# A change to a kernel

A Trainium2 kernel in raw Bass. Each change is traced through the code before it is run; then its result is given, and at the end why.

## The inputs

From the reference program:

~~~python
D_MODEL = 1024
BATCH = 1
SEQ = 1024
DEPTH = 1
CHUNK = 64
RET_HEADS = 8
RET_DQK = 64
RET_DV = 128
SB_HEADS = 8
SB_DH = 64
SB_BLOCK = 128
D_FF = 4 * D_MODEL
ROPE_BASE = 10000.0
EPS = 1e-6
RET_QK = RET_HEADS * RET_DQK
RET_V = RET_HEADS * RET_DV
SB_W = SB_HEADS * SB_DH
IN_SPLITS = (RET_QK, RET_QK, RET_V, RET_V, SB_W, SB_W, SB_W, D_MODEL, D_MODEL)
D_IN = 2 * RET_QK + 2 * RET_V + 3 * SB_W + 2 * D_MODEL
kernel_name = "hybrid_retention_stickbreaking_block"
_drawn_inputs = setup_inputs
def setup_inputs(seed: int = 0) -> dict:
    key = jax.random.key(seed)
    ks = jax.random.split(key, 18)
    nrm = jax.random.normal
    f32 = jnp.float32
    x = nrm(ks[0], (BATCH, SEQ, D_MODEL), f32)
    c = nrm(ks[1], (BATCH, D_MODEL), f32)
    offset = jax.random.randint(ks[2], (BATCH, 1), 0, 256, dtype=jnp.int32) * CHUNK
    positions = (offset + jnp.arange(SEQ, dtype=jnp.int32)[None, :]).astype(jnp.int32)
    ada_w = nrm(ks[3], (DEPTH, D_MODEL, 6 * D_MODEL), f32) * D_MODEL ** -0.5
    ada_b = 0.01 * nrm(ks[4], (DEPTH, 6 * D_MODEL), f32)
    pre_mix_g = 1.0 + 0.02 * nrm(ks[5], (DEPTH, D_MODEL), f32)
    post_mix_g = 1.0 + 0.02 * nrm(ks[6], (DEPTH, D_MODEL), f32)
    pre_ffn_g = 1.0 + 0.02 * nrm(ks[7], (DEPTH, D_MODEL), f32)
    post_ffn_g = 1.0 + 0.02 * nrm(ks[8], (DEPTH, D_MODEL), f32)
    w_in = nrm(ks[9], (DEPTH, D_MODEL, D_IN), f32) * D_MODEL ** -0.5
    ret_gn_g = 1.0 + 0.02 * nrm(ks[10], (DEPTH, RET_V), f32)
    w_ret_branch = nrm(ks[11], (DEPTH, RET_V, D_MODEL), f32) * RET_V ** -0.5
    w_sb_branch = nrm(ks[12], (DEPTH, SB_W, D_MODEL), f32) * SB_W ** -0.5
    w_out = nrm(ks[13], (DEPTH, D_MODEL, D_MODEL), f32) * D_MODEL ** -0.5
    w_ff1 = nrm(ks[14], (DEPTH, D_MODEL, D_FF), f32) * D_MODEL ** -0.5
    w_ff2 = nrm(ks[15], (DEPTH, D_FF, D_MODEL), f32) * D_FF ** -0.5
    return {"x": x, "c": c, "positions": positions, "ada_w": ada_w, "ada_b": ada_b,
            "pre_mix_g": pre_mix_g, "post_mix_g": post_mix_g, "pre_ffn_g": pre_ffn_g,
            "post_ffn_g": post_ffn_g, "w_in": w_in, "ret_gn_g": ret_gn_g,
            "w_ret_branch": w_ret_branch, "w_sb_branch": w_sb_branch, "w_out": w_out,
            "w_ff1": w_ff1, "w_ff2": w_ff2}
def setup_inputs(seed=0):
    import zlib
    import numpy as np
    out = dict(_drawn_inputs(seed))
    spreads = {}
    factors = {'ada_b': 3.199,
     'pre_mix_g': 3.441,
     'post_mix_g': 4.805,
     'pre_ffn_g': 53.121,
     'post_ffn_g': 81.11,
     'ret_gn_g': 60.729}
    for name, (base, spread) in spreads.items():
        noise = np.random.default_rng([zlib.crc32(name.encode()), seed]).standard_normal(out[name].shape)
        drawn = base * np.exp(spread * noise) if base else spread * noise
        out[name] = __import__('jax').numpy.asarray(drawn.astype(out[name].dtype))
    for name, factor in factors.items():
        out[name] = (out[name] * factor).astype(out[name].dtype)
    return out
~~~

## The kernel

This version passes the check below. Parts that the changes do not touch are left out, as marked.

~~~python
import math
from contextlib import ExitStack
import numpy as np
import concourse.bass as bass
from concourse import mybir
P = 128
D = 1024
S = 1024
T = S // P
KC = D // P
HALF = 512
CHUNK = 64
# ... lines 13 to 22 left out
OUT_G, OUT_TILES = 8, 4
FF_G, FF_TILES = 8, 36
FF_UNITS, FF_PRODS, FF_EVS = 11, 7, 32
# ... lines 26 to 36 left out
TL_OUT = TL_MERGE + MERGE_G * MERGE_TILES
TL_FF = TL_OUT + OUT_G * OUT_TILES
EA_STICK = 16
EA_GATE = EA_STICK + 16 * STICK_G
EA_RET = EA_GATE + 8 * GATE_G
EA_MERGE = EA_RET + 8 * RET_G
EA_OUT = EA_MERGE + 4 * MERGE_G
EA_FF = EA_OUT + OUT_TILES * OUT_G
EV_GATE = 0
EV_RET = EV_GATE + 8 * GATE_G
# ... lines 47 to 57 left out
MIX = [(c, slice(0, S)) for c in range(6)] + [(c, slice(th * HALF, (th + 1) * HALF)) for th in range(2) for c in (6, 7)]
# ... lines 59 to 79 left out
ADA_RING = 3
# ... lines 81 to 94 left out
        self.eng, self.sem, self.n, self.add = eng, sem, 0, None
# ... lines 96 to 100 left out
        self.add, self.first, self.per = it * per, self.n, per
    def leave(self, turns):
        assert self.n - self.first == self.per, (self.n - self.first, self.per)
        self.n, self.add = self.first + turns * self.per, None
def build_block(nc, x, wstream, ada, ada_rows, smalls, pos, ident, maskd, dprime, adab, postg, out, m1_dram, mods, x2_dram):
# ... lines 106 to 109 left out
    with ctx:
        def sem(name):
            return ctx.enter_context(nc.semaphore(name))
        def sb(name, shape, dt, c=ctx):
            return c.enter_context(nc.sbuf_tensor(name, shape, dt))
# ... lines 115 to 123 left out
        ones = sb("ones", [P, 1], f32)
# ... lines 125 to 127 left out
        with ExitStack() as c:
            a_hi = sb("a_hi", [P, KC, S], f32r, c)
            a_lo = sb("a_lo", [P, KC, S], f32r, c)
        with ExitStack() as c:
            ada_s = sb("ada_s", [P, 2 * ADA_V, D], f32, c)
        with ExitStack() as c:
            hid = sb("hid", [P, 4, S], f32, c)
            w2 = sb("w2", [P, 4, RAW], f32, c)
            gtg2 = sb("gtg2", [P, D], f32, c)
# ... lines 137 to 167 left out
        with ExitStack() as c:
# ... lines 169 to 172 left out
            acc = sb("acc", [P, 4, 2, HALF], f32, c)
# ... lines 174 to 192 left out
        xb = fs_f[:, 0:4, :]
        adab2, postg2 = fs_f[:, 4, :], fs_f[:, 5, :]
# ... lines 195 to 205 left out
        ps = ctx.enter_context(nc.psum_tensor("ps", [P, 8, HALF], f32))
        pg = ps[:, 0:4, :]
        px = ps[:, 4:8, :]
        o_banks = ps[:, 3:5, 0:RET_DV]
        s_banks = ps[:, 5:7, 0:P]
        kv_bank = ps[:, 7, 0:2 * RET_DV]
        def norm_bank(u):
# ... lines 213 to 218 stand in the diff
            return ps[:, x % 3, 0:w]
        smalls_in, x_in0, x_in1, c_ready = sem("smalls_in"), sem("x_in0"), sem("x_in1"), sem("c_ready")
        raw_full = [sem("raw_full0"), sem("raw_full1")]
        zero_set = sem("zero_set")
        w_split, out_whi = sem("w_split"), sem("out_whi")
        gemm_done = sem("gemm_done")
        ev_act, ev_dve = sem("ev_act"), sem("ev_dve")
        ada_sum = sem("ada_sum")
        ada_acc, ada_row_in = sem("ada_acc"), [sem(f"ada_row_in{n}") for n in range(ADA_RING)]
        ada_mm, ada_ev, mods_out = sem("ada_mm"), sem("ada_ev"), sem("mods_out")
# ... lines 229 to 243 left out
        gl_mm, mix_hi, mix_lo = sem("gl_mm"), sem("mix_hi"), sem("mix_lo")
        rows_in, gtg_ready, x_in = sem("rows_in"), sem("gtg_ready"), [sem("x_in_lo"), sem("x_in_hi"), sem("x_in_last")]
        y_root, x2_root, x2_ready, x2_out, n2_x, n2_tr, n2_sc, n2_split = (
            sem("y_root"), sem("x2_root"), sem("x2_ready"), sem("x2_out"), sem("n2_x"), sem("n2_tr"), sem("n2_sc"), sem("n2_split"))
        ff_sq, ff_hi, ff_lo, ff_s = sem("ff_sq"), sem("ff_hi"), sem("ff_lo"), sem("ff_s")
        w2_in, ff_whi, ff_wlo, ff_t, ff_ev = [sem(f"w2_in{b}") for b in range(4)], sem("ff_whi"), sem("ff_wlo"), sem("ff_t"), sem("ff_ev")
        fin_root, fin_x2 = sem("fin_root"), sem("fin_x2")
        fin_ready, out_done, rows2_in = sem("fin_ready"), sem("out_done"), sem("rows2_in")
        gtg2_ready = sem("gtg2_ready")
        block = ctx.enter_context(nc.Block())
        @block.sync
        def _(sp):
            def load(src, slot, after):
                if after is not None:
                    sp.wait_ge(*after)
                sp.dma_start(raw[:, slot, :], src).then_inc(raw_full[slot], 16)
            sp.dma_start(sm[:, :], smalls[:, :]).then_inc(smalls_in, 16)
            sp.dma_start(pos_i[:, :], pos[:, :]).then_inc(smalls_in, 16)
            sp.dma_start(id_f[:, :], ident[:, :]).then_inc(smalls_in, 16)
            sp.dma_start(msk_f[:, :], maskd[:, :]).then_inc(smalls_in, 16)
            xv = x.rearrange("(t p) d -> p t d", p=P)
            sp.dma_start(xs[:, 0:4, :], xv[:, 0:4, :]).then_inc(x_in0, 16)
            load(wstream[0, :, :], 0, None)
            load(wstream[1, :, :], 1, None)
            sp.dma_start(xs[:, 4:8, :], xv[:, 4:8, :]).then_inc(x_in1, 16)
            for n in range(ADA_V):
                sp.dma_start(ada_s[:, 2 * n:2 * n + 2, :],
# ... lines 271 to 274 left out
            def ada_rows_in(lo, hi):
                for m in range(lo, hi):
                    if m >= ADA_RING:
                        sp.wait_ge(ada_acc, m - ADA_RING + 1)
                    sp.dma_start(ada_r[:, m % ADA_RING, :], ada_rows[m, :, :]).then_inc(ada_row_in[m % ADA_RING], 16)
            for n in range(1, PC_GATE + 3):
# ... lines 281 to 289 stand in the diff
            ada_rows_in(26, 32)
            with sp.Fori(PC_GATE + 7, PC_FF) as n:
                for slot in range(2):
                    load(wstream[ds(2 * n + slot, 1), :, :].rearrange("a p n -> (a p) n"), slot,
                         (w_split, 4 * n + 2 * slot - 2))
            def unit(g, j):
                return wstream[ds(2 * PC_FF + 8 * g + j, 1), :, :].rearrange("a p n -> (a p) n")
            def ff_second(g, b, after):
                sp.wait_ge(*after)
                sp.dma_start(w2[:, b, :], unit(g, 4 + b)).then_inc(w2_in[b], 16)
            for c in range(2):
# ... lines 301 to 306 stand in the diff
                last = FF_UNITS * (g - 1)
                for c in range(2):
                    load(unit(g, c), c, (ff_wlo, last + 2 + c + 1))
                for b, p in ((0, P5), (1, P7), (3, P3), (2, P2)):
                    ff_second(g, b, (ff_wlo, last + 4 + p + 1))
# ... lines 312 to 314 left out
            for t in range(T):
                sp.wait_ge(fin_ready, t + 1)
                sp.dma_start(ov[:, t, :], y[:, t, :]).then_inc(out_done, 16)
            sp.wait_ge(out_done, 16 * T)
        @block.gpsimd
        def _(pool):
            def piece(n, use, slot, free):
                if free is not None:
                    pool.wait_ge(gemm_done, free)
                for h in range(2):
                    part = slice(h * RAW, (h + 1) * RAW)
                    pool.wait_ge(raw_full[h], 16 * use)
                    nc.gpsimd.tensor_tensor(w_hi[:, slot, part], raw[:, h, :], zero[:, 0:1].broadcast_to([P, RAW]), ALU.add).then_inc(w_split, 1)
                    pool.wait_ge(w_split, 4 * n + 2 * h + 1)
                    nc.gpsimd.tensor_tensor(w_lo[:, slot, part], raw[:, h, :], w_hi[:, slot, part].bitcast(f32),
                                            ALU.subtract).then_inc(w_split, 1)
# ... lines 331 to 348 left out
            for j in range(5, OUT_G):
                for h in range(2):
                    part = slice(h * RAW, (h + 1) * RAW)
                    pool.wait_ge(out_whi, 2 * (j - 5) + h + 1)
                    nc.gpsimd.tensor_tensor(w_lo[:, j % 2, part], raw[:, h, :], w_hi[:, j % 2, part].bitcast(f32),
                                            ALU.subtract).then_inc(w_split, 2)
# ... lines 355 to 359 left out
            def ff_group(g):
                first = isinstance(g, int)
# ... lines 362 to 369 left out
                add(t2, b22, b11, ALU.subtract).then_inc(ff_t, 1)
# ... lines 371 to 374 left out
                add(t4, t2, b21, ALU.subtract).then_inc(ff_t, 1)
                add(b12, b22, b12, ALU.subtract).then_inc(ff_t, 1)
# ... lines 377 to 399 left out
        def _(pe):
            def tile(outp, lhs, rhs, chunks, sem=gemm_done, ready=None):
                for k in range(chunks):
                    if ready:
                        pe.wait_ge(*ready(k))
                    (lh, ll), (rh, rl) = lhs(k), rhs(k)
                    nc.tensor.matmul(outp, lh, rh, start=(k == 0), stop=False)
                    nc.tensor.matmul(outp, lh, rl, start=False, stop=False)
                    last = nc.tensor.matmul(outp, ll, rh, start=False, stop=(k == chunks - 1))
                last.then_inc(sem, 1)
            def piece_T(n, slot, xh, xl, free, banks=pg, chunks=KC, cols=256, order=TT, after=None):
                pe.wait_ge(w_split, 4 * n + 4)
                for j, (m, th) in enumerate(order):
                    if free(j) is not None:
                        pe.wait_ge(*free(j))
                    tile(banks[:, j % 4, :],
                         lambda k: tuple(w[:, slot, k * cols + m * P:k * cols + (m + 1) * P] for w in (w_hi, w_lo)),
                         lambda k: (xh[:, k, th * HALF:(th + 1) * HALF], xl[:, k, th * HALF:(th + 1) * HALF]),
# ... lines 418 to 432 stand in the diff
            pe.wait_ge(smalls_in, 64)
            def x_transposed(u):
                th, c = divmod(u, KC)
                pe.wait_ge(n1_x, 4 * (th + 1))
                bank, left = norm_bank(u)
                if left:
                    pe.wait_ge(ev_act, left)
                for q in range(4):
                    last = nc.tensor.transpose(bank[:, q * P:(q + 1) * P],
# ... lines 442 to 485 left out
            def times_v(U):
                G, k = divmod(U, N_UNITS)
                i, b0, b1, _ = UNITS[k]
                g, sub = divmod(G, 2)
# ... lines 490 to 503 left out
            def stick_tile(n, k0=0, k1=KC):
                kind, at, tok = STICK_TILE[n]
                piece = 3 * (at // 2) + 2 * (at % 2) if kind in "qk" else 3 * at + 1 if kind == "v" else PC_GATE
                slot = piece % 2
                if k0 == 0:
# ... lines 509 to 513 left out
                    if n >= 4:
                        pe.wait_ge(*((ev_act, EA_STICK + n - 1) if STICK_TILE[n - 2][0] in "va" else (qk_low, LOW_AFTER[n - 1])))
# ... lines 516 to 523 left out
                if k1 == KC:
                    last.then_inc(gemm_done, 1)
            def gate_tile(j):
# ... lines 527 to 530 left out
                else:
                    pe.wait_ge(ev_act, EA_GATE + 3)
                tile(pg[:, j, :], lambda k: tuple(w[:, 1, k * 256 + m * P:k * 256 + (m + 1) * P] for w in (w_hi, w_lo)),
                     lambda k: tuple(a[:, k, th * HALF:(th + 1) * HALF] for a in (a_hi, a_lo)), KC)
            stick_tile(0)
            stick_tile(1)
            for U in range(ALL_UNITS + 2):
# ... lines 538 to 540 left out
                    scores(U)
                for n, k0, k1 in STICK_BESIDE.get(U, ()):
                    stick_tile(n, k0, k1)
                if U >= ALL_UNITS:
                    gate_tile(U - ALL_UNITS)
                if U >= 2:
# ... lines 547 to 554 stand in the diff
                n = PC_GATE + 3 * g
                if g:
                    piece_T(n, g % 2, a_hi, a_lo, lambda j: (ev_dve, ev - 3 + j))
                    ada_row(1)
                    piece_T(n + 1, 1 - g % 2, a_hi, a_lo, lambda j: (ev_act, ea + j + 1))
                    ada_row(2)
# ... lines 561 to 564 left out
                piece_T(n + 2, g % 2, sbt_hi, sbt_lo, lambda j: (ev_act, ea + j + 5) if j < 4 else (ev_dve, ev + j - 3),
                        chunks=4, cols=HALF, order=tuple((m, th) for m in range(4) for th in range(2)))
                ada_row(3 * g)
            def ret_group(g, sub, it):
                ea, ev = EA_RET + 8 * g, EV_RET + 12 * g
                n = PC_RET + 3 * g
                def qk_transposed(i):
                    pe.wait_ge(rot_done, 8 * g + i + 1)
                    if i >= 2:
                        pe.wait_ge(qkT_ready, 8 * g + i - 1)
                    for m in range(2):
                        last = nc.tensor.transpose(px[:, i % 2, m * P:(m + 1) * P], qk[:, i, m * P:(m + 1) * P], id_f[:, :])
                    last.then_inc(qk_tr, 1)
                def before(t):
# ... lines 579 to 587 stand in the diff
                        last = nc.tensor.matmul(s_banks[:, h, :], qkT[64 * h:64 * h + 64, i, P:2 * P],
                                                qkT[64 * h:64 * h + 64, i, 0:P], start=True, stop=True)
                    last.then_inc(s_done, 1)
                def g_steps(lo, hi):
                    for step in range(lo, hi):
                        (m, th), k = TT[step // KC], step % KC
                        out_ = pg[:, step // KC, :]
                        (wh, wl), (xh, xl) = ((a[:, sub, k * 256 + m * P:k * 256 + (m + 1) * P] for a in (w_hi, w_lo)),
                                              (a[:, k, th * HALF:(th + 1) * HALF] for a in (a_hi, a_lo)))
                        nc.tensor.matmul(out_, wh, xh, start=(k == 0), stop=False)
                        nc.tensor.matmul(out_, wh, xl, start=False, stop=False)
                        last = nc.tensor.matmul(out_, wl, xh, start=False, stop=(k == KC - 1))
                        if k == KC - 1:
                            last.then_inc(gemm_done, 1)
                pe.wait_ge(ev_act, ea + 8)
# ... lines 603 to 643 left out
            piece_T(PC_MERGE, 0, a_hi, a_lo, lambda j: (ev_dve, EV_MERGE - 3 + j), after=last_r)
            pe.wait_ge(r_lo_done, 4 * RET_G)
            piece_T(PC_MERGE + 1, 1, r_hi, r_lo, lambda j: None, banks=px)
            with pe.Fori(1, MERGE_G) as g:
                piece_T(PC_MERGE + 2 * g, 0, a_hi, a_lo, lambda j: (ev_act, EA_MERGE + 4 * g - 3 + j))
                piece_T(PC_MERGE + 2 * g + 1, 1, r_hi, r_lo, lambda j: (ev_dve, EV_MERGE + 4 * g - 3 + j), banks=px)
            def h2_transposed(u):
                th, c = divmod(u, KC)
                pe.wait_ge(n2_x, 4 * (th + 1))
                if u >= 4:
                    pe.wait_ge(n2_split, 2 * (u - 3))
                for q in range(4):
                    src = xb[:, q, c * P:(c + 1) * P] if th else x_lo[:, 2 * q + c // 4, (c % 4) * P:(c % 4 + 1) * P]
# ... lines 657 to 664 stand in the diff
                        h2_transposed(2 * idx)
# ... lines 666 to 672 stand in the diff
                return tuple(f[:, slot, c, t * P:(t + 1) * P] for f in (f_hi, f_lo))
            def ff_hidden(g, order):
                for j, (c, th) in enumerate(order):
                    pe.wait_ge(ff_wlo, FF_UNITS * g + c + 1)
                    if j >= 4 or isinstance(g, int) and g == 0:
                        pe.wait_ge(ev_act, EA_FF + 8 * g + j - 3)
                    else:
                        pe.wait_ge(ff_ev, FF_EVS * g - FF_EVS + E_P3 + j + 1)
                    tile(pg[:, j % 4, :],
                         lambda k: tuple(w[:, c, k * P:(k + 1) * P] for w in (w_hi4, w_lo4)),
                         lambda k: tuple(r_[:, k, th * HALF:(th + 1) * HALF] for r_ in (r_hi, r_lo)), KC,
                         ready=(lambda k: (n2_split, 4 * j + 2 * k + 2)) if isinstance(g, int) and g == 0 and j % 4 == 0 else None)
                    if isinstance(g, int) and g == 0 and j in (2, 3):
                        for u in range(4 * j, 4 * j + 4):
                            h2_transposed(u)
            def product(g, i, banks, start, free):
                pe.wait_ge(ff_wlo, FF_UNITS * g + 4 + i + 1)
                pe.wait_ge(ff_lo, FF_PRODS * g + i + 1)
                for t in range(4):
                    if free(t) is not None:
                        pe.wait_ge(*free(t))
# ... lines 694 to 698 left out
                    last.then_inc(gemm_done, 1)
            def ff_group(g):
                ea, ev = EA_FF + 8 * g, FF_EVS * g
                first = isinstance(g, int)
# ... lines 703 to 710 left out
            def ff_last(g):
                ev = FF_EVS * g
                ff_hidden(g, H_TOKENS)
                for n in range(16):
                    t, d = divmod(n, 2)
                    bank = ps[:, (n + 4) % 8, :]
                    if n < 4:
                        pe.wait_ge(ff_ev, ev - FF_EVS + E_P2 + n + 1)
                    elif n < 8:
                        pe.wait_ge(ev_act, EA_FF + 8 * g + n + 1)
                    else:
                        pe.wait_ge(ff_ev, ev + n - 7)
# ... lines 723 to 744 left out
        def _(act):
            own = Steps(act, act_own)
# ... lines 747 to 759 left out
            act.wait_ge(ada_ev, 2)
            for u in range(16):
# ... lines 762 to 765 left out
                nc.scalar.activation(hf[:, u % 2, :], norm_bank(u)[0], ACT.Identity, bias=shift1[:, c:c + 1],
                                     scale=scale1[:, c:c + 1]).then_inc(ev_act, 1)
            act.wait_ge(n1_split, 32)
            def high(n):
                kind, at, tok = STICK_TILE[n]
                bank = tile_bank(n)
                act.wait_ge(gemm_done, TL_STICK + n + 1)
                if kind == "v":
                    nc.scalar.activation(vs[:, at, tok, :, :].rearrange("p a d -> p (a d)"), bank[:, 0:256], ACT.Copy).then_inc(ev_act, 1)
                elif kind == "a":
                    m, th = TT[tok]
                    nc.scalar.activation(m1s[:, m, th * HALF:(th + 1) * HALF], bank, ACT.Sigmoid).then_inc(ev_act, 1)
                else:
                    nc.scalar.activation(qk_hi[at % 2][:, "qk".index(kind), tok * HALF:(tok + 1) * HALF], bank, ACT.Copy,
                                         scale=SB_DH ** -0.5 if kind == "q" else 1.0).then_inc(ev_act, 1)
            high(0)
            high(1)
            for U in range(ALL_UNITS + 3):
                if U >= 3 and (U - 3) % N_UNITS in LAST_UNIT:
# ... lines 785 to 787 left out
                    nc.scalar.activation(sbt_f[:, G, i * P:(i + 1) * P], px[:, 2, 0:P], ACT.Copy).then_inc(sbt_ready, 1)
                if 2 <= U < ALL_UNITS + 2:
# ... lines 790 to 792 left out
                    nc.scalar.activation(aT[:, :, 0:w], px[:, 0:2, 0:w], ACT.Copy).then_inc(at_ready, 1)
# ... lines 794 to 799 left out
                        nc.scalar.activation(uu[:, U % 2, h, HALF - w:HALF], z, ACT.Sigmoid, scale=-1.0).then_inc(sg_done, 1)
                        nc.scalar.activation(sg[:, U % 2, h, 0:w], z, ACT.Sigmoid).then_inc(sg_done, 1)
                for n, _, k1 in STICK_BESIDE.get(U, ()):
                    if k1 == KC:
                        high(n)
# ... lines 805 to 811 stand in the diff
                for j in range(8):
                    if g == 0 and j < 4:
                        continue
                    m, th = TT[j % 4]
                    act.wait_ge(gemm_done, TL_GATE + GATE_TILES * g + j + 1)
                    nc.scalar.activation(m1s[:, 4 * g + 2 * (j // 4) + m, th * HALF:(th + 1) * HALF],
                                         pg[:, j % 4, :], ACT.Sigmoid).then_inc(ev_act, 1)
# ... lines 819 to 825 left out
            act.wait_ge(ev_dve, 8 * GATE_G)
            act.dma_start(m1_dram[:, :, :], m1s[:, :, :]).then_inc(m1_out, 16)
            def ret_group(g, sub):
                act.dma_start(dp[:, sub, :, :], dprime[ds(g, 1), :, :, :].rearrange("a p h n -> (a p) h n")).then_inc(dp_in[sub], 16)
                tl = TL_RET + RET_TILES * g
                for i in range(T):
                    act.wait_ge(gemm_done, tl + 8 + i + 1)
                    nc.scalar.activation(vr[:, i, :], pg[:, i % 4, 0:256], ACT.Copy).then_inc(ev_act, 1)
                    act.wait_ge(qk_tr, 8 * g + i + 1)
                    nc.scalar.activation(qkT[:, i, :], px[:, i % 2, 0:256], ACT.Copy).then_inc(qkT_ready, 1)
                for i in range(T):
                    act.wait_ge(o_done, 8 * g + i + 1)
                    nc.scalar.activation(qk[:, i, :].rearrange("p (h n) -> p h n", h=2),
                                         o_banks, ACT.Copy).then_inc(o_copied, 1)
                act.wait_ge(rvar_ready, 2 * g + 2)
                nc.scalar.activation(tiny[:, 48:64], tiny[:, 32:48], ACT.Sqrt).then_inc(rroot_done, 1)
                for j in range(4):
                    act.wait_ge(gemm_done, tl + 16 + j + 1)
                    if j >= 2:
                        act.wait_ge(ev_dve, EV_RET + 12 * g + 8 + j - 1)
                    nc.scalar.activation(wide[:, j % 2, :], pg[:, j % 4, :], ACT.Sigmoid).then_inc(sig_done, 1)
                for u in range(4):
                    th, h = divmod(u, 2)
                    act.wait_ge(r_gated, 4 * g + u + 1)
                    nc.scalar.activation(r_hi[:, ds(2 * g + h, 1), th * HALF:(th + 1) * HALF].rearrange("p a n -> p (a n)"),
                                         wide[:, u % 2, :], ACT.Copy).then_inc(r_hi_done, 1)
# ... lines 852 to 856 left out
            with act.Fori(0, MERGE_G) as g:
                for j in range(4):
                    act.wait_ge(gemm_done, TL_MERGE + MERGE_TILES * g + j + 1)
                    act.wait_ge(gl_mm, 4 * g + j + 1)
                    nc.scalar.activation(gate[:, j % 2, :], pg[:, j, :], ACT.Sigmoid).then_inc(ev_act, 1)
            act.wait_ge(gemm_done, TL_MERGE + MERGE_TILES * (MERGE_G - 1) + 4)
# ... lines 863 to 866 left out
            xv = x.rearrange("(t p) d -> p t d", p=P)
# ... lines 868 to 870 left out
            for q in range(4):
                act.dma_start(x_lo[:, 2 * q:2 * q + 2, :], halves(xv[:, q, :])).then_inc(x_in[0], 16)
# ... lines 873 to 876 left out
            def square_y(t):
                act.wait_ge(ev_act, EA_OUT + (16 if t < 4 else 29 + t - 4))
                root_mean_square(y[:, t, :], tiny[:, t:t + 1], tiny[:, 16 + t:17 + t], y_root)
            def square_x2(t):
                act.wait_ge(x2_ready, t + 1)
                act.dma_start(x2_dram[:, t, :], y[:, t, :]).then_inc(x2_out, 16)
# ... lines 883 to 888 left out
            def out_high(j, h):
                act.wait_ge(raw_full[h], 16 * (RAW_OUT // 2 + j + 1))
                act.wait_ge(gemm_done, TL_OUT + OUT_TILES * (j - 1))
                nc.scalar.activation(w_hi[:, j % 2, h * RAW:(h + 1) * RAW], raw[:, h, :], ACT.Copy).then_inc(out_whi, 1)
            def ff_high(c):
                act.wait_ge(raw_full[c % 2], 16 * (RAW_FF // 2 + c // 2 + 1))
                act.wait_ge(gemm_done, TL_FF - 4 if c < 2 else TL_FF)
                nc.scalar.activation(w_hi4[:, c, :], raw[:, c % 2, :], ACT.Copy).then_inc(ff_whi, 1)
            act.wait_ge(cols_ready, 1)
            for e in range(OUT_TILES * OUT_G):
                p, q = divmod(e % 16, 4)
                idx = e - 16
                act.wait_ge(gemm_done, TL_OUT + e + 1)
                if e % 16 == 0:
                    act.wait_ge(mix_lo, 6 if e == 0 else 10)
                nc.scalar.activation(y[:, 4 * (e // 16) + q, p * 256:(p + 1) * 256], pg[:, e % 4, 0:256], ACT.Copy).then_inc(ev_act, 1)
                if idx == -1:
                    act.wait_ge(gtg_ready, 1)
                    for t in range(4, 7):
                        act.dma_start(x_hi[:, 2 * t - 8:2 * t - 6, :], halves(xv[:, t, :])).then_inc(x_in[1], 16)
# ... lines 909 to 918 left out
                    ff_high(3)
                if 8 <= idx < 12:
                    scale_h2(2 * idx - 16)
                    scale_h2(2 * idx - 15)
                if idx >= 12:
# ... lines 924 to 930 stand in the diff
                scale_h2(u)
            act.dma_start(gtg2[:, :], mods[3:4, :].broadcast_to([P, D])).then_inc(rows2_in, 16)
            act.dma_start(adab2, adab[5:6, :].broadcast_to([P, D])).then_inc(rows2_in, 16)
            act.dma_start(postg2, postg[1:2, :].broadcast_to([P, D])).then_inc(rows2_in, 16)
            def w_high(slot, src, free, *ready):
                act.wait_ge(*ready)
                act.wait_ge(gemm_done, free)
                nc.scalar.activation(w_hi4[:, slot, :], src, ACT.Copy).then_inc(ff_whi, 1)
            def w_first(g, c):
                w_high(c, raw[:, c % 2, :], TL_FF + FF_TILES * g + C_FREE[c], raw_full[c % 2], 16 * (RAW_FF // 2 + c // 2 + 1) + 32 * g)
            def hidden(g, order, j):
                c, th = order[j]
                part = hid[:, c, th * HALF:(th + 1) * HALF]
                act.wait_ge(gemm_done, TL_FF + FF_TILES * g + j + 1)
                nc.scalar.activation(part, pg[:, j % 4, :], ACT.Relu).then_inc(ev_act, 1)
                act.wait_ge(ev_act, EA_FF + 8 * g + j + 1)
                nc.scalar.activation(part, part, ACT.Square).then_inc(ff_sq, 1)
            def ff_group(g):
                tl, first = TL_FF + FF_TILES * g, isinstance(g, int)
                order = H_TOKENS if first else H_ORDER
                def w_second(i, src, *ready):
                    w_high(P_WSLOT[i], src, tl + (W_FREE_TOKENS if first else W_FREE)[i], *ready)
                def f_high(i, src, *ready):
                    act.wait_ge(*ready)
                    act.wait_ge(gemm_done, tl + F_FREE[i])
                    nc.scalar.activation(f_hi[:, P_FSLOT[i], :, :], src, ACT.Copy).then_inc(ff_hi, 1)
                if not first:
                    w_first(g, 2)
                    w_first(g, 3)
                    act.wait_ge(ff_lo, FF_PRODS * g)
                for j in range(4):
# ... lines 962 to 969 stand in the diff
                hidden(g, order, 4)
                if first:
                    w_second(P1, b11, w2_in[0], 16 * g + 16)
                hidden(g, order, 5)
                if not first:
                    w_second(P6, t2, ff_t, 4 * g + 2)
                hidden(g, order, 6)
                if first:
                    hidden(g, order, 7)
                    w_second(P4, t4, ff_t, 4 * g + 3)
                f_high(P4, a22, ff_sq, 8 * g + (8 if first else 7))
                if first:
                    w_second(P6, t2, ff_t, 4 * g + 2)
                f_high(P6, s2, ff_s, 4 * g + 2)
                if not first:
# ... lines 985 to 995 left out
            def ff_last(g):
                tl = TL_FF + FF_TILES * g
                def f_high(dst, src, free, sq):
                    act.wait_ge(ff_sq, 8 * g + sq)
                    act.wait_ge(gemm_done, free)
                    nc.scalar.activation(dst, src, ACT.Copy).then_inc(ff_hi, 1)
# ... lines 1002 to 1031 left out
        def _(dve):
            own = Steps(dve, dve_own)
# ... lines 1034 to 1083 left out
            for u in range(16):
                th, c = divmod(u, KC)
                cols = slice(th * HALF, (th + 1) * HALF)
# ... lines 1087 to 1090 left out
            def low(n):
                kind, at, tok = STICK_TILE[n]
                m, cols = "qk".index(kind), slice(tok * HALF, (tok + 1) * HALF)
                dve.wait_ge(ev_act, EA_STICK + n + 1)
                V.scalar_tensor_tensor(qk_lo[at % 2][:, m, cols], tile_bank(n), 1.0 if m else SB_DH ** -0.5,
                                       qk_hi[at % 2][:, m, cols].bitcast(f32), ALU.mult, ALU.subtract).then_inc(qk_low, 1)
# ... lines 1097 to 1099 left out
            for U in range(ALL_UNITS):
                G, k = divmod(U, N_UNITS)
                _, b0, b1, diagonal = UNITS[k]
                w, slot = (b1 - b0) * P, U % 2
# ... lines 1104 to 1109 left out
                for h in range(2):
                    run = uu[:, slot, h, HALF - w:HALF if diagonal else HALF + 1][:, ::-1]
                    dve.wait_ge(sg_done, 4 * U + 2 * h + 1)
                    V.tensor_tensor_scan(run, run, run, 1.0, ALU.mult, ALU.bypass).then_inc(scan_done, 1)
# ... lines 1114 to 1118 left out
                V.tensor_tensor(sg[:, slot, :, 0:w], sg[:, slot, :, 0:w], uu[:, slot, :, HALF - w + 1:HALF + 1], ALU.mult).then_inc(a_done, 1)
# ... lines 1120 to 1123 left out
            for G in range(4):
                V.tensor_copy(sbt_hi[:, G, :], sbt_f[:, G, :]).then_inc(sbt_split, 1)
                dve.wait_ge(sbt_split, 2 * G + 1)
                V.tensor_tensor(sbt_lo[:, G, :], sbt_f[:, G, :], sbt_hi[:, G, :].bitcast(f32), ALU.subtract).then_inc(sbt_split, 1)
            def ada_step(m):
                v, hv, n = m // 8, m // 4 % 2, m % 4
                sums, slot = acc[:, v, hv, :], m % ADA_RING
                dve.wait_ge(ada_row_in[slot], 16 * (m // ADA_RING + 1))
                for e in range(2):
                    k = 2 * n + e
                    part = ada_r[:, slot, e * HALF:(e + 1) * HALF]
                    if e:
                        dve.wait_ge(ada_half, m + 1)
                    elif n:
                        dve.wait_ge(ada_acc, m)
                    if k == 0:
                        last = V.tensor_scalar(sums, part, silu_c[:, 0:1], None, ALU.mult)
                    else:
                        last = V.scalar_tensor_tensor(sums, part, silu_c[:, k:k + 1], sums, ALU.mult, ALU.add)
# ... lines 1143 to 1163 stand in the diff
                    tmp = rtmp[:, :].rearrange("p (a h d) -> p a h d", a=4, h=2)
                    cos = cosT[:, i:i + 1, :].unsqueeze(1).broadcast_to([P, 4, 2, 32])
                    sin = sinT[:, i:i + 1, :].unsqueeze(1).broadcast_to([P, 4, 2, 32])
                    V.tensor_tensor(dst, psum4(i), cos, ALU.mult)
                    V.tensor_tensor(tmp, psum4(i)[:, :, ::-1, :], sin, ALU.mult).then_inc(ev_dve, 1)
                    dve.wait_ge(ev_dve, ev + i + 1)
                    V.tensor_tensor(dst[:, :, 0, :], dst[:, :, 0, :], tmp[:, :, 0, :], ALU.subtract)
                    V.tensor_tensor(dst[:, :, 1, :], dst[:, :, 1, :], tmp[:, :, 1, :], ALU.add).then_inc(rot_done, 1)
                    dve.wait_ge(rot_done, 8 * g + i + 1)
                for i in range(T):
                    dve.wait_ge(qk_tr, 8 * g + i + 1)
                    for h in range(2):
                        part = qk[:, i, P + 64 * h:P + 64 * h + 64]
                        last = V.tensor_scalar(part, part, sm[:, ds(C_KDEC + 2 * g + h, 1)], None, ALU.mult)
# ... lines 1178 to 1186 left out
                dve.wait_ge(dp_in[sub], 16 * (it + 1))
                for i in range(T):
# ... lines 1189 to 1191 left out
                    V.tensor_tensor(st_sb[:, i % 2, :, :], s_banks, dp[:, sub, :, :], ALU.mult).then_inc(st_ready, 1)
                    if i < T - 1:
# ... lines 1194 to 1196 left out
                        else:
# ... lines 1198 to 1200 left out
                            V.scalar_tensor_tensor(state[:, i % 2, :], state[:, (i - 1) % 2, :], sm[:, ds(C_CHUNK + g, 1)], kv_bank,
                                                   ALU.mult, ALU.add).then_inc(state_done, 1)
# ... lines 1203 to 1212 left out
                for h in range(2):
                    V.tensor_scalar(tiny[:, 32 + 8 * h:40 + 8 * h], mv[:, h, :, 1], sm[:, ds(C_ROW2 + 2 * g + h, 1)], EPS,
                                    ALU.mult, ALU.add).then_inc(rvar_ready, 1)
# ... lines 1216 to 1231 left out
                def low(u):
                    th, h = divmod(u, 2)
                    cols = slice(th * HALF, (th + 1) * HALF)
# ... lines 1235 to 1255 left out
            def merge(g, after=None):
                for j in range(4):
                    m, th = TT[j]
                    cols = slice(th * HALF, (th + 1) * HALF)
                    dst = m1[:, 2 * g + m, cols] if isinstance(g, int) else m1[:, ds(2 * g + m, 1), cols].rearrange("p a n -> p (a n)")
                    dve.wait_ge(gemm_done, TL_MERGE + MERGE_TILES * g + 4 + j + 1)
                    dve.wait_ge(ev_act, EA_MERGE + 4 * g + j + 1)
                    V.tensor_tensor(gate[:, j % 2, :], px[:, j, :], gate[:, j % 2, :], ALU.mult).then_inc(ev_dve, 1)
                    dve.wait_ge(ev_dve, EV_MERGE + 4 * g + j + 1)
                    V.tensor_tensor(dst, dst, gate[:, j % 2, :], ALU.add).then_inc(gl_mm, 1)
                    if after:
                        after(j)
            def split_mixed(lo, hi):
                for u in range(lo, hi):
                    c, cols = MIX[u]
                    dve.wait_ge(mix_hi, u + 1)
                    V.tensor_tensor(a_lo[:, c, cols], m1[:, c, cols], a_hi[:, c, cols].bitcast(f32), ALU.subtract).then_inc(mix_lo, 1)
# ... lines 1273 to 1282 left out
            V.tensor_tensor(gtg1, gtg1, x_hi[:, 2:4, :], ALU.mult).then_inc(gtg_ready, 1)
# ... lines 1284 to 1286 left out
            def add_y(t):
# ... lines 1288 to 1290 left out
                if t in (0, 4, 7):
                    dve.wait_ge(*{0: (x_in[0], 64), 4: (x_in[1], 48), 7: (x_in[2], 16)}[t])
                V.tensor_tensor(halves(y[:, t, :]), halves(y[:, t, :]), x_tile(t), ALU.add).then_inc(x2_ready, 1)
            def norm_x2(t):
                dve.wait_ge(x2_root, t + 1)
                dve.wait_ge(x2_ready, t + 1)
                own(V.reciprocal(tiny[:, 40 + t:41 + t], tiny[:, 24 + t:25 + t]))
                if t == 4:
                    dve.wait_ge(gemm_done, TL_FF)
                V.tensor_scalar(halves(xb[:, t - 4, :]) if t >= 4 else x_tile(t), halves(y[:, t, :]),
                                tiny[:, 40 + t:41 + t], None, ALU.mult).then_inc(n2_x, 1)
            def split_h2(u):
                th, c = divmod(u, KC)
                cols = slice(th * HALF, (th + 1) * HALF)
                dve.wait_ge(n2_sc, u + 1)
                V.tensor_copy(r_hi[:, c, cols], px[:, u % 4, :]).then_inc(n2_split, 1)
                dve.wait_ge(n2_split, 2 * u + 1)
                V.tensor_tensor(r_lo[:, c, cols], px[:, u % 4, :], r_hi[:, c, cols].bitcast(f32), ALU.subtract).then_inc(n2_split, 1)
            for step, t in (((add_y, 0), (add_y, 1), (add_y, 2), (norm_x2, 0), (add_y, 3), (norm_x2, 1), (norm_x2, 2), (norm_x2, 3))
                            + tuple((split_h2, u) for u in range(8))
# ... lines 1311 to 1323 stand in the diff
                own(V.scalar_tensor_tensor(y[:, t, :], y[:, t, :], tiny[:, 32 + t:33 + t], gtg2[:, :], ALU.mult, ALU.mult))
                if t == 0:
                    dve.wait_ge(fin_x2, 32)
# ... lines 1327 to 1341 stand in the diff
                dve.wait_ge(ff_wlo, FF_UNITS * g + 4 + P4 + 1)
                dve.wait_ge(ff_s, 4 * g + 1)
                V.tensor_tensor(s2, a22, a21, ALU.subtract).then_inc(ff_s, 1)
# ... lines 1345 to 1350 stand in the diff
                V.tensor_tensor(s2, a12, s2, ALU.subtract).then_inc(ff_s, 1)
                f_low(P5, a11)
                for t in range(4):
                    evict(P4, t, pg[:, t, :], 1, 0, ALU.subtract, ev)
                f_low(P7, a21)
                for t in range(4):
                    evict(P6, t, px[:, t, :], 0, 1, ALU.add, ev)
                f_low(P3, s2)
                for t in range(4):
                    evict(P5, t, pg[:, t, :], 1, 1, ALU.add, ev)
                f_low(P2, a12)
                for t in range(4):
                    evict(P7, t, px[:, t, :], 1, 0, ALU.add, ev + E_P4 + t + 1)
                    evict(P7, t, px[:, t, :], 1, 1, ALU.add, ev + E_P5 + t + 1)
                for t in range(4):
                    evict(P3, t, pg[:, t, :], 0, 1, ALU.add, ev + E_P6 + t + 1)
                for t in range(4):
                    evict(P2, t, px[:, t, :], 0, 0, ALU.add, ev + E_P1 + t + 1)
                dve.wait_ge(ff_ev, ev + FF_EVS)
            def ff_last(g):
                tl, ev = TL_FF + FF_TILES * g, FF_EVS * g
                for n, src in enumerate((a11, a12, a21, a22)):
                    hi, lo = (f_hi[:, n, :, :], f_lo[:, n, :, :]) if n < 3 else (f_last_hi, f_last_lo)
                    dve.wait_ge(ff_hi, FF_PRODS * g + n + 1)
                    V.tensor_tensor(lo, src, hi.bitcast(f32), ALU.subtract).then_inc(ff_lo, 1)
                for n in range(16):
                    t, d = divmod(n, 2)
                    dst = y[:, t, d * HALF:(d + 1) * HALF]
                    dve.wait_ge(gemm_done, tl + 8 + n + 1)
                    V.tensor_tensor(dst, dst, ps[:, (n + 4) % 8, :], ALU.add).then_inc(ff_ev, 1)
# ... lines 1381 to 1387 left out
def weight_pieces(w_in, w_ret, w_sb, w_out, w_ff1, w_ff2):
# ... lines 1389 to 1394 left out
    ps = []
# ... lines 1396 to 1428 left out
def kernel(x, c, positions, ada_w, ada_b, pre_mix_g, post_mix_g, pre_ffn_g, post_ffn_g,
# ... lines 1430 to 1433 left out
    cols = lambda v: np.asarray(v).reshape(-1, P).T
# ... lines 1435 to 1464 left out
~~~

## The check

Each version is built for the chip and then run in the instruction-level simulator with its race detector on. The run must end, and the outputs must be finite and agree with the reference within bounds. A version can fail by a data race, a semaphore race, a deadlock, NaN or inf, wrong values, a read of memory that it has not written, or a refusal by the build. The simulator fills memory that was never written with NaN and refuses most reads of bytes that still belong to an earlier tile.

## Change 1, to the kernel above

~~~diff
--- before.py
+++ after.py
@@ -213,6 +213,10 @@
             bank = u if u < 7 else 0 if u == 7 else (2, 4, 5, 6)[u % 4]
             left = 0 if u < 7 else 1 if u == 7 else (3, 5, 6, 7)[u - 8] if u < 12 else u - 3
             return ps[:, bank, :], left
+        def ada_bank(v, hv):
+            return px[0:1, (0, 2, 0, 0)[v] + hv, :]
+        def qk_bank(t):
+            return ps[:, (6, 7, 0, 1, 2, 3, 6, 7)[t], 0:256]
         def tile_bank(n):
             return ps[:, n, :] if n < 2 else ps[:, 3, :] if n % 2 == 0 else ps[:, 7, :]
         def z_bank(x, w):
@@ -281,9 +285,9 @@
                 piece_in(n)
             ada_rows_in(0, 6)
             piece_in(PC_GATE + 3)
-            ada_rows_in(6, 14)
+            ada_rows_in(6, 12)
             piece_in(PC_GATE + 4)
-            ada_rows_in(14, 19)
+            ada_rows_in(12, 19)
             piece_in(PC_GATE + 5)
             ada_rows_in(19, 26)
             piece_in(PC_GATE + 6)
@@ -301,6 +305,8 @@
                 load(unit(0, c), c, (w_split, 4 * PC_FF - 2 + 2 * c))
             for c in range(2, 4):
                 load(unit(0, c), c - 2, (ff_wlo, c - 1))
+            sp.wait_ge(gemm_done, TL_FF)
+            sp.dma_start(xb[:, 3, :], x.rearrange("(t p) d -> p t d", p=P)[:, 7, :]).then_inc(x_in[2], 16)
             for b in range(4):
                 ff_second(0, b, (gemm_done, TL_FF))
             with sp.Fori(1, FF_G) as g:
@@ -418,15 +424,15 @@
                          chunks)
                     if after:
                         after(j)
-            def piece_N(n, slot, xh, xl, free, chunks=KC, cols=256, after=None, tiles=range(T)):
+            def piece_N(n, slot, xh, xl, free, chunks=KC, cols=256, after=None, tiles=range(T), bank=lambda t: pg[:, t % 4, 0:256], ready=None):
                 pe.wait_ge(w_split, 4 * n + 4)
                 for t in tiles:
                     if free(t) is not None:
                         pe.wait_ge(*free(t))
-                    tile(pg[:, t % 4, 0:cols],
+                    tile(bank(t),
                          lambda k: (xh[:, k, t * P:(t + 1) * P], xl[:, k, t * P:(t + 1) * P]),
                          lambda k: tuple(w[:, slot, k * cols:(k + 1) * cols] for w in (w_hi, w_lo)),
-                         chunks)
+                         chunks, ready=ready if t == tiles[0] else None)
                     if after:
                         after(t)
             pe.sem_inc(gemm_done, 1)
@@ -547,8 +553,10 @@
                     times_v(U - 2)
             def ada_row(v):
                 pe.wait_ge(ada_acc, 8 * v + 8)
+                if v == 3:
+                    pe.wait_ge(ada_ev, 2 + 2 * v)
                 for hv in range(2):
-                    last = nc.tensor.matmul(px[0:1, 2 * (v % 2) + hv, :], ones[:, 0:1], acc[:, v, hv, :], start=True, stop=True)
+                    last = nc.tensor.matmul(ada_bank(v, hv), ones[:, 0:1], acc[:, v, hv, :], start=True, stop=True)
                 last.then_inc(ada_mm, 1)
             for g in range(GATE_G):
                 ea, ev = EA_GATE + 8 * g, EV_GATE + 8 * g
@@ -579,9 +587,10 @@
                     if g and t < 3:
                         for u in ((0, 1), (2,), (3,))[t]:
                             r_transposed(g - 1, u)
-                piece_N(n, sub, a_hi, a_lo, lambda t: (ev_dve, ev - 3 + t), after=before)
+                piece_N(n, sub, a_hi, a_lo, lambda t: None if t < 2 else (ev_dve, ev - 5 + t) if t < 6 else (ev_dve, ev + t - 5),
+                        after=before, bank=qk_bank)
                 piece_N(n + 1, 1 - sub, a_hi, a_lo,
-                        lambda t: (ev_dve, ev + 5 + t) if t < 4 else (ev_act, ea + t - 3), after=qk_transposed)
+                        lambda t: (ev_dve, ev + 3 + t) if t < 4 else (ev_act, ea + t - 3), after=qk_transposed)
                 def scores(i):
                     pe.wait_ge(qkT_ready, 8 * g + (8 if i == 0 else i + 1))
                     for h in range(2):
@@ -657,8 +666,8 @@
                     last = nc.tensor.transpose(px[:, u % 4, q * P:(q + 1) * P], src, id_f[:, :])
                 last.then_inc(n2_tr, 1)
             for p in range(OUT_G):
-                if p in (0, 4):
-                    pe.wait_ge(mix_lo, 8 if p == 0 else 10)
+                if p == 4:
+                    pe.wait_ge(mix_lo, 10)
                 def after(t):
                     idx = 4 * p + t % 4 - 24
                     if 0 <= idx < 4:
@@ -666,7 +675,8 @@
                         h2_transposed(2 * idx + 1)
                 piece_N(PC_OUT + p, p % 2, a_hi, a_lo,
                         lambda t: (ev_act, EA_MERGE + 4 * MERGE_G - 3 + t) if p == 0 else (ev_act, EA_OUT + 4 * p + t % 4 - 3),
-                        after=after, tiles=range(4 * (p // 4), 4 * (p // 4) + 4))
+                        after=after, tiles=range(4 * (p // 4), 4 * (p // 4) + 4),
+                        ready=(lambda k: (mix_lo, (2, 2, 2, 3, 4, 6, 7, 8)[k])) if p == 0 else None)
             def weight_half(slot, c):
                 return tuple(w[:, slot, c * HALF:(c + 1) * HALF] for w in (w_hi4, w_lo4))
             def hidden_half(slot, c, t):
@@ -805,7 +815,7 @@
             def row_out(v):
                 act.wait_ge(ada_mm, 2 + v + 1)
                 for hv in range(2):
-                    nc.scalar.activation(acc[0:1, v, hv, :], px[0:1, 2 * (v % 2) + hv, :], ACT.Copy).then_inc(ada_ev, 1)
+                    nc.scalar.activation(acc[0:1, v, hv, :], ada_bank(v, hv), ACT.Copy).then_inc(ada_ev, 1)
                 act.wait_ge(ada_ev, 2 + 2 * v + 2)
                 act.dma_start(mods[v:v + 1, :], acc[0:1, v, :, :].rearrange("p a n -> p (a n)")).then_inc(mods_out, 16)
             for g in range(GATE_G):
@@ -924,7 +934,6 @@
                     square_y(idx - 8)
                 if idx >= 14:
                     square_x2(idx - 10)
-            act.dma_start(xb[:, 3, :], xv[:, 7, :]).then_inc(x_in[2], 16)
             square_x2(6)
             square_x2(7)
             for u in range(8, 16):
@@ -962,8 +971,6 @@
                     hidden(g, order, j)
                     if j == 1 and not first:
                         w_second(P1, b11, w2_in[0], 16 * g + 16)
-                if first:
-                    act.wait_ge(gtg2_ready, 1)
                 f_high(P1, a11, ff_sq, 8 * g + 4)
                 if not first:
                     w_second(P4, t4, ff_t, 4 * g + 3)
@@ -1143,21 +1150,21 @@
                     last.then_inc((ada_half, ada_acc)[e], 1)
             dve.wait_ge(at_tr, ALL_UNITS)
             for g in range(GATE_G):
-                for m in range(14, 28) if g else range(6):
+                for m in range(12, 28) if g else range(4):
                     ada_step(m)
                 for j in range(8):
-                    if j < 4 or not g:
-                        ada_step((28 if g else 6) + j)
                     m, th = divmod(j, 2)
                     dst = m1s[:, 4 * g + m, th * HALF:(th + 1) * HALF]
                     dve.wait_ge(gemm_done, TL_GATE + GATE_TILES * g + 8 + j + 1)
                     dve.wait_ge(ev_act, EA_GATE + 8 * g + 8)
                     V.tensor_tensor(dst, pg[:, j % 4, :], dst, ALU.mult).then_inc(ev_dve, 1)
+                    if j < 4 or not g:
+                        ada_step((28 if g else 4) + j)
             dve.wait_ge(mods_out, 16 * 4)
             def ret_group(g, sub, it):
                 tl, ev = TL_RET + RET_TILES * g, EV_RET + 12 * g
                 def psum4(i):
-                    return pg[:, i % 4, 0:256].rearrange("p (a h d) -> p a h d", a=4, h=2)
+                    return qk_bank(i).rearrange("p (a h d) -> p a h d", a=4, h=2)
                 for i in range(T):
                     dve.wait_ge(gemm_done, tl + i + 1)
                     dst = qk[:, i, :].rearrange("p (a h d) -> p a h d", a=4, h=2)
@@ -1311,13 +1318,11 @@
                             + ((add_y, 4), (add_y, 5), (norm_x2, 4), (add_y, 6), (norm_x2, 5), (add_y, 7), (norm_x2, 6), (norm_x2, 7))
                             + tuple((split_h2, u) for u in range(8, 16))):
                 step(t)
-            dve.wait_ge(n2_x, T)
-            dve.wait_ge(x2_out, 16 * T)
-            own(V.memset(y, 0.0))
-            dve.wait_ge(rows2_in, 48)
-            own(V.tensor_tensor(gtg2[:, :], gtg2[:, :], adab2, ALU.add))
-            V.tensor_tensor(gtg2[:, :], gtg2[:, :], postg2, ALU.mult).then_inc(gtg2_ready, 1)
-            dve.wait_ge(gtg2_ready, 1)
+            def second_gate_row():
+                dve.wait_ge(rows2_in, 48)
+                own(V.tensor_tensor(gtg2[:, :], gtg2[:, :], adab2, ALU.add))
+                V.tensor_tensor(gtg2[:, :], gtg2[:, :], postg2, ALU.mult).then_inc(gtg2_ready, 1)
+                dve.wait_ge(gtg2_ready, 1)
             def finish(t):
                 dve.wait_ge(fin_root, t + 1)
                 own(V.reciprocal(tiny[:, 32 + t:33 + t], tiny[:, 16 + t:17 + t]))
@@ -1327,15 +1332,24 @@
                 V.tensor_tensor(y[:, t, :], y[:, t, :], rl_f[:, t, :], ALU.add).then_inc(fin_ready, 1)
             def ff_group(g):
                 tl, ev = TL_FF + FF_TILES * g, FF_EVS * g
+                first = isinstance(g, int)
                 def f_low(i, src):
                     dve.wait_ge(ff_hi, FF_PRODS * g + i + 1)
                     V.tensor_tensor(f_lo[:, P_FSLOT[i], :, :], src, f_hi[:, P_FSLOT[i], :, :].bitcast(f32), ALU.subtract).then_inc(ff_lo, 1)
                 def evict(i, t, bank, th, d, op, before):
                     dst = y[:, 4 * th + t, d * HALF:(d + 1) * HALF]
                     dve.wait_ge(gemm_done, tl + 8 + 4 * i + t + 1)
+                    if first and before == ev:
+                        if op == ALU.subtract:
+                            V.tensor_scalar(dst, bank, -1.0, None, ALU.mult).then_inc(ff_ev, 1)
+                        else:
+                            V.tensor_copy(dst, bank).then_inc(ff_ev, 1)
+                        return
                     dve.wait_ge(ff_ev, before)
                     V.tensor_tensor(dst, dst, bank, op).then_inc(ff_ev, 1)
                 f_low(P1, a11)
+                if first:
+                    second_gate_row()
                 dve.wait_ge(ff_sq, 8 * g + (6 if isinstance(g, int) else 4))
                 V.tensor_tensor(a21, a11, a21, ALU.subtract).then_inc(ff_s, 1)
                 dve.wait_ge(ff_sq, 8 * g + (8 if isinstance(g, int) else 7))
@@ -1345,6 +1359,8 @@
                 f_low(P4, a22)
                 f_low(P6, s2)
                 V.tensor_tensor(a11, s2, a11, ALU.add).then_inc(ff_s, 1)
+                if first:
+                    dve.wait_ge(x2_out, 16 * T)
                 for t in range(4):
                     evict(P1, t, px[:, t, :], 0, 0, ALU.add, ev)
                 dve.wait_ge(ff_sq, 8 * g + 8)
~~~

### Trace

1. Hunks in order.
 - `ada_bank` puts rows v=0..3 on ps banks 4/5, 6/7, 4/5, 4/5. `qk_bank` maps t=0..7 to banks 6,7,0,1,2,3,6,7.
 - SP: ada rows split 6..11 / 12..18. The `xb[:, 3, :]` load moves from ACT to SP behind `gemm_done >= TL_FF`.
 - PE: `piece_N` gains `bank` and `ready`; `ada_row(3)` waits on `ada_ev`; retention waits are renumbered; the output projection replaces `mix_lo >= 8` by per-chunk waits.
 - ACT: `row_out` reads `ada_bank`; the x load and the `gtg2_ready` wait go.
 - DVE: ada steps move behind the evictions; the `y` memset goes; `second_gate_row` moves; first evictions overwrite `y`.

2. Ada row 3. Old banks were 6/7, now 4/5, which row 2 holds. PE waits `ada_ev >= 2 + 2*3 = 8`. `row_out(v)` ends at `2 + 2*v + 2`, so 8 means that row 2 has been copied out. It also means that row 1 has left banks 6/7, which matters for step 4.

3. Can the first `qk_transposed` of group 0 overwrite banks 4/5 while ACT still reads row 3? It waits for `rot_done >= 1`. DVE rotates only after `dve.wait_ge(mods_out, 16 * 4)`, and the fourth DMA follows `row_out(3)`'s copies. That wait is still in place.

4. Retention banks, `ev = EV_RET + 12*g`.
 - Tiles 2..5 wait ev-3..ev for banks 0..3, the same pairs as before.
 - Tile 6 (bank 6) waits ev+1, tile 0's eviction; tile 7 waits ev+2, tile 1's.
 - Second piece: bank 0 was last tile 2, evicted at ev+3, and `ev + 3 + t` gives ev+3 at t=0; t=3 gives ev+6, tile 5's eviction.
 - Tiles 0 and 1 have no wait. For g=0 step 2 orders them. For g>0, `s_banks` (bank 6) and `kv_bank` (bank 7) are read by DVE. PE's waits on `st_ready` and `state_done`, and the banks of `r_transposed`, are in lines left out.
 - Scores into bank 6 wait `qkT_ready >= 8g+8`, after every rotation.

5. Ada steps.
 - g=0 runs 0..3, then 4+j after each of eight evictions, giving 4..11. g=1 runs 12..27, then 28..31. All 32 come once, in order.
 - A stall? Row 5 waits `ada_acc >= 3`, met by the first four steps. Row 11 waits 9, so step 8, which follows eviction j=4 of PC_GATE+2, a piece already loaded. Row 31 waits 29, so step 28, after eviction j=0 of PC_GATE+5, also loaded earlier. `ada_row(0)` needs step 7, after j=3, and that tile precedes it on PE. No cycle shows.

6. The moved x load. SP waits `gemm_done >= TL_FF`, the bound that `norm_x2(4)` uses before writing its neighbour `xb[:, 0, :]`. ACT's earlier position stood behind the wait for the last output tile, the same count. `add_y(7)` waits `x_in[2] >= 16`, from one DMA. SP stands behind `ff_wlo` 1 and 2, fed by `ff_high(0)` and `ff_high(1)`. Their call places are left out, but `square_x2(6)` still follows the output loop on ACT.

7. The per-chunk waits of the output projection:
 `ready=(lambda k: (mix_lo, (2, 2, 2, 3, 4, 6, 7, 8)[k])) if p == 0 else None`.
 The producer is
 `dve.wait_ge(mix_hi, u + 1)` and `V.tensor_tensor(a_lo[:, c, cols], ...).then_inc(mix_lo, 1)`, with `c, cols = MIX[u]`. MIX lists c=0..5 whole, then (6, first half), (7, first half), then the second halves. Counting from zero, chunk c of tile 0 is written when `mix_lo` is 1,2,3,4,5,6,7,8 for c=0..7.
 - k=0: needs 1, waits 2. k=1: needs 2, waits 2. Both covered.
 - k=2: needs 3, waits 2. k=3: needs 4, waits 3. k=4: needs 5, waits 4. Each is one short.
 - k=5, 6, 7: 6, 7, 8, exact.
 Is there an offset in `mix_lo`? The removed wait was 8 for the first four tokens and 10 for the rest. These equal the eight and ten MIX entries required, so an offset does not fit.

8. Could another wait cover chunk 2? The tile reads `a_hi[:, 2, 0:128]` and `a_lo[:, 2, 0:128]`. Before it PE waits on `w_split` for the weights and on `ev_act >= EA_MERGE + 4*MERGE_G - 3`, one sigmoid of the last merge group. The new `a_hi` cannot be written before PE's last read of it in piece PC_MERGE+6, and ACT's wait for that group's fourth tile stands after the sigmoid loop. So the ev_act value does not imply the mixed copies.
 `mix_lo >= 2` implies `mix_hi >= 2` only, so neither half of chunk 2 is ordered: ACT's write of `a_hi[:, 2]` and DVE's write of `a_lo[:, 2]` are both open against the matmul. PE waits on 2 and may issue chunk 2 directly after chunk 1, a few hundred ns later, while a 1024-column fp32 DVE subtract takes over a microsecond by the Trainium skill's `tensor_tensor` formula. The calls of `split_mixed` are left out; a different call order there is the only thing that could change the count.

9. Removed memset. For g=0, `before == ev` holds for P1 (0,0), P4 (1,0), P6 (0,1) and P5 (1,1): the four quadrants of `y`, each with t=0..3, so all of `y` is written before any accumulation. P4 writes the negated bank, matching a subtraction from zero. Later products wait `ev + E_.. + t + 1`. The `x2_out >= 16*T` wait now stands before P1's eviction, the first write. Copy and scale from PSUM into SBUF fp32 are legal on DVE.

10. The removed `gtg2_ready` wait on ACT. `adab2` and `postg2` are `fs_f` rows 4 and 5. `f_high(P6)` waits `ff_s >= 2`, which DVE raises after `second_gate_row`; `f_high(P1)` and `f_high(P4)` do not. Whether these overlap rows 4 and 5 depends on P_FSLOT and the layout, both left out. DVE's own f_low(P1) precedes the gate row under the same condition.

11. Weighing. Banks, counts of ada steps and the overwriting evictions hold on the printed lines. The table in step 7 is one short for chunks 2, 3 and 4, and nothing printed orders these reads. The forecast is a data race between PE reading `a_hi`/`a_lo` chunk 2 and the ACT/DVE writes. The open point is the left-out call order of `split_mixed`.

Verdict before the run: it fails with a data race (chance of passing: 27 in 100).

### Result

The version failed with a data race.

~~~text
RaceCondition: Single-core race (core 0)
READ(a_hi) without proper synchronization with prior op WRITE(a_hi) which is Activation instruction #520, but this READ is only synchronized with Activation instructions through #519.
Prior Instruction I-9935 : ACT Activation wait:S[gl_mm]>=14 out=[dt.float32r@a_hi_set+2048:[[8192, 128], [1, 1024]]] in=[dt.float32@m1_set+2048:[[8192, 128], [1, 1024]], 0, 1, 0] func=ActivationFunctionType.Copy  update:S[mix_hi]++1
Current Instruction I-6611 :  PE Matmult wait:S[mix_lo]>=2 out=[dt.float32@ps_set:[[4096, 128], [1, 256]]] in=[dt.float32r@w_hi_set+512:[[4096, 128], [1, 256]], dt.float32r@a_hi_set+2048:[[8192, 128], [1, 128]]] start_tensor_calc=False stop_tensor_calc=False tile_size=(128, 128) tile_position=(0, 0) 
~~~

## Trying a fix

Step 7 found this fault. The message's PE Matmult, wait `S[mix_lo]>=2`, reads `a_hi` at +2048, which is chunk 2 at two rows of 1024; the open write is the Activation that raises `mix_hi`, third entry of `MIX`. Chunks 3 and 4 carry the same short count.

~~~diff
--- before.py
+++ after.py
@@ -677,5 +677,5 @@
                         lambda t: (ev_act, EA_MERGE + 4 * MERGE_G - 3 + t) if p == 0 else (ev_act, EA_OUT + 4 * p + t % 4 - 3),
                         after=after, tiles=range(4 * (p // 4), 4 * (p // 4) + 4),
-                        ready=(lambda k: (mix_lo, (2, 2, 2, 3, 4, 6, 7, 8)[k])) if p == 0 else None)
+                        ready=(lambda k: (mix_lo, (2, 2, 3, 4, 5, 6, 7, 8)[k])) if p == 0 else None)
             def weight_half(slot, c):
                 return tuple(w[:, slot, c * HALF:(c + 1) * HALF] for w in (w_hi4, w_lo4))
~~~

Each chunk k of tile 0 now waits for at least k + 1 splits, and every split follows its `mix_hi` copy, so both operands are ordered. The last chunk still waits for 8, which covers tiles 1 to 3. No semaphore gains an increment. The counts stay below the old bound of 8, so a deadlock is unlikely. The risk is a second race hidden by this one, in the moved x load or the dropped `gtg2_ready` wait, whose neighbours are left out. Chance of passing: 77 in 100.

The patched version passed the check.

The patched version passed, so these per-chunk counts are enough in the simulator; it was not run on a chip. The patch cures the fault. Chunk 0 keeps a wait for 2 where, by the count in step 7, 1 is enough. The forecast says "The counts stay below the old bound of 8", but chunk 7 waits for exactly 8. No run tested the other hunks alone.

## Why change 1 failed

The rule: where one engine reads what another engine wrote, the consumer's wait must reach its own producer's increment, unless another wait, a drain or a barrier already orders the access. It comes from the code and the message. Before the change, one wait for `mix_lo` 8 stood before the whole first group and covered all eight chunks of the first token half. The Trainium skill's architecture page calls unsynced concurrent access to the same memory a real hazard, so a chip could multiply stale activations (not run).

The trace in hindsight. Step 7 decided it, and step 8 followed the shortage to ACT's write of `a_hi[:, 2]`.

Step 7 has a false phrase: "The removed wait was 8 for the first four tokens and 10 for the rest". Only the 8 was removed; `if p == 4: pe.wait_ge(mix_lo, 10)` stays. The 8 also stood for the first four token tiles (512 tokens), not four tokens. The inference from eight and ten entries stands.

The result settles the doubt over the left-out `split_mixed` calls: no order there covered the read. Steps 4, 6 and 10 rested on left-out lines; the patched version, which passes with those edits unchanged, shows no fault there in the simulator.

To carry over. When one wait for a whole buffer is split into per-chunk waits, list the producer's increments in order and check, entry by entry, that each chunk's threshold reaches its own increment or that another wait, a drain or a barrier already orders the read.
